# A change to a kernel

A Trainium2 kernel in raw Bass. Each change is traced through the code before it is run; then its result is given, and at the end why.

## The inputs

From the reference program:

~~~python
D_MODEL = 1024
BATCH = 1
SEQ = 512
DEPTH = 2
DEC_BATCH = 8
DEC_SEQ = 4
PAST_LEN = 4096
PAGE_SIZE = 128
BR_W = D_MODEL // 2
N_BRANCH = 3
A_HD = 64
A_HEADS = BR_W // A_HD
LORA_W = 64
LORA_A = 64
LORA_G = 128
A_COLS = 3 * BR_W + LORA_W + LORA_A + LORA_G
B_HD = 128
B_HEADS = BR_W // B_HD
C_HD = 128
C_HEADS = BR_W // C_HD
B_COLS = 4 * BR_W
C_COLS = 4 * BR_W
GATE_COLS = N_BRANCH * D_MODEL
IN_COLS = A_COLS + B_COLS + C_COLS + GATE_COLS
D_FF = ((8 * D_MODEL // 3 + 255) // 256) * 256
CHUNK = 64
RMS_EPS = 1e-6
RWKV_GN_EPS = 64e-5
GN_EPS = 1e-5
F_FLOOR = 1e-30
ROPE_BASE = 10000.0
kernel_name = "hybrid_rwkv7_retnet_hgrn2_step"
_drawn_inputs = setup_inputs
def setup_inputs(seed: int = 0) -> dict:
    key = jax.random.key(seed)
    ks = iter(jax.random.split(key, 32))
    nrm = lambda shape, s: jax.random.normal(next(ks), shape, jnp.float32) * s
    return {
        "x_prompt": nrm((BATCH, SEQ, D_MODEL), 1.0),
        "x_sample": nrm((DEC_BATCH, DEC_SEQ, D_MODEL), 1.0),
        "state_rwkv_shift": nrm((DEPTH, DEC_BATCH, A_COLS), 1.0),
        "state_rwkv_wkv": nrm((DEPTH, DEC_BATCH, A_HEADS, A_HD, A_HD), 0.3),
        "state_ret": nrm((DEPTH, DEC_BATCH, B_HEADS, B_HD, B_HD), 0.3),
        "state_hgrn": nrm((DEPTH, DEC_BATCH, C_HEADS, C_HD, C_HD), 0.3),
        "norm_mix": 1.0 + nrm((DEPTH, D_MODEL), 0.02),
        "w_in": nrm((DEPTH, D_MODEL, IN_COLS), D_MODEL ** -0.5),
        "rwkv_mu": jax.random.uniform(next(ks), (DEPTH, A_COLS), jnp.float32),
        "rwkv_w0": jax.random.uniform(next(ks), (DEPTH, BR_W), jnp.float32, -6.0, -1.0),
        "rwkv_w2": nrm((DEPTH, LORA_W, BR_W), 0.5 * LORA_W ** -0.5),
        "rwkv_a0": nrm((DEPTH, BR_W), 0.1),
        "rwkv_a2": nrm((DEPTH, LORA_A, BR_W), LORA_A ** -0.5),
        "rwkv_g2": nrm((DEPTH, LORA_G, BR_W), LORA_G ** -0.5),
        "rwkv_kk": 0.85 + nrm((DEPTH, BR_W), 0.02),
        "rwkv_ka": 1.0 + nrm((DEPTH, BR_W), 0.02),
        "rwkv_rk": nrm((DEPTH, BR_W), 0.1),
        "rwkv_ln_w": 1.0 + nrm((DEPTH, BR_W), 0.02),
        "rwkv_ln_b": nrm((DEPTH, BR_W), 0.02),
        "ret_gn": 1.0 + nrm((DEPTH, BR_W), 0.02),
        "hgrn_lb": nrm((DEPTH, BR_W), 1.0),
        "hgrn_gn": 1.0 + nrm((DEPTH, BR_W), 0.02),
        "w_branch": nrm((DEPTH, N_BRANCH, BR_W, D_MODEL), BR_W ** -0.5),
        "w_out": nrm((DEPTH, D_MODEL, D_MODEL), D_MODEL ** -0.5),
        "norm_ffn": 1.0 + nrm((DEPTH, D_MODEL), 0.02),
        "w_ffn_in": nrm((DEPTH, D_MODEL, 2 * D_FF), D_MODEL ** -0.5),
        "w_ffn_out": nrm((DEPTH, D_FF, D_MODEL), D_FF ** -0.5),
        "norm_final": 1.0 + nrm((D_MODEL,), 0.02),
    }
def setup_inputs(seed=0):
    import zlib
    import numpy as np
    out = dict(_drawn_inputs(seed))
    spreads = {}
    factors = {'rwkv_ln_w': 6.6,
     'rwkv_ln_b': 6.302,
     'ret_gn': 5.977,
     'hgrn_gn': 5.64,
     'norm_ffn': 2.704,
     'norm_final': 3.098}
    for name, (base, spread) in spreads.items():
        noise = np.random.default_rng([zlib.crc32(name.encode()), seed]).standard_normal(out[name].shape)
        drawn = base * np.exp(spread * noise) if base else spread * noise
        out[name] = __import__('jax').numpy.asarray(drawn.astype(out[name].dtype))
    for name, factor in factors.items():
        out[name] = (out[name] * factor).astype(out[name].dtype)
    return out
~~~

## The kernel

This version passes the check below. Parts that the changes do not touch are left out, as marked.

~~~python
from contextlib import ExitStack
import concourse.bass as bass
from concourse import mybir
import math
import numpy as np
F32 = mybir.dt.float32
F32R = mybir.dt.float32r
ACT = mybir.ActivationFunctionType
ALU = mybir.AluOpType
P = 128
D = 1024
KD = D // P
SEQ, DEC_B, DEC_T = 512, 8, 4
DEC = DEC_B * DEC_T
TOK = SEQ + DEC
HT = TOK // 2
DEPTH, STAGES = 2, 4
HD = 64
NC = TOK // HD + 1
TOKP = NC * HD
C = 128
BR_W = 512
FF_T = 22
GROUPS, PER = 3, 3
UPW = 1 + SEQ + DEC_B * (1 + DEC_T)
# ... lines 26 to 31 left out
X_READY = 2 * KD + 1
LEVELS = [1, 2, 4, 8, 16, 32, 64]
class Turns:
# ... lines 35 to 46 left out
    def place(self, phase, use):
        return self.at[phase, use][0]
    def earlier(self, layer, phase, i, use):
# ... lines 50 to 56 stand in the diff
B_AND_C = ["B_sc", "B_kt", "A_var", "C_sc0", "B_kv", "C_sc1", "B_dkv", "C_sc2", "C_sc3", "C_sc4", "B_mean", "C_sc5",
           "B_var", "C_sc6", "C_sc7", "C_kt", "C_kv", "C_dkv", "C_var"]
Q_JOBS = ["zw", "za", "zg", "ss"] + SMALL_A + B_AND_C
P_HEAD = [("B0", 1), ("B1", 0), ("G0", 1), ("B2", 0), ("B3", 1), ("C0", 0), ("C1", 1), ("C2", 0), ("A_out", 1), ("C3", 0)]
NEXT = ["N0", "N1", "N2"]
# ... lines 62 to 71 left out
def stage_jobs(ph):
    return [(n, f"P{i}") for n, i in P_HEAD + P_TAIL[ph]] + [(n, f"Q{i % 2}") for i, n in enumerate(Q_JOBS)]
MERGE = [f"b{u}{c}" for u in range(2) for c in range(3)]
# ... lines 75 to 81 stand in the diff
    ("out", KD // 2, [("t0", "P0"), ("t1", "P1")]),
    ("norm2", 1, [("sum", "Q1")]),
    ("ffn1", FF_T // 2, [("g0", "P0"), ("u0", "Q0"), ("g1", "P1"), ("u1", "Q1")]),
    ("ffn2", 2, [("o0", "P0"), ("o1", "P1"), ("o2", "Q0"), ("o3", "Q1")]),
# ... lines 86 to 96 left out
    ("last", 1, [(n, (i + 1) % RING) for i, n in enumerate(tiles_of("last"))]),
# ... lines 98 to 102 left out
def in_halves(uses, before):
    return [(use + half, 2 * ((before + t) % 2) + h) for t, use in enumerate(uses) for h, half in enumerate("ab")]
SPLIT_HERE = ("lora", "first", "stage", "last")
SPLIT_TURNS = Turns([
    ("lora", 1, in_halves(["t0", "t1"], 0)),
    ("first", 1, in_halves(NEXT, 2)),
# ... lines 109 to 117 stand in the diff
PRODUCTS = """par shift_diff shout xm0 xm1 xm2 pads xv_pads kkr sq floor ln rn kk kt k2 beta bsum dc dca ea er ek pc
 ar_a ar_r bt ktl bonus n16 l lo t1 nl4 l8
 sdec um vm A_sq A_rstd A_n A_y2 A_o
 B_g B_c0 B_c1 B_rot B_q B_k B_qd B_vm B_s B_sq B_rstd B_n B_o
 C_g C_f0 C_f C_k0 C_qp C_tot C_vm C_s C_dk C_sq C_rstd C_n C_o C_lvl C_add""".split()
def trunk(nc, A, OUT, XD):
    with ExitStack() as ctx:
# ... lines 125 to 130 left out
        def blocks(v, n):
            return v.rearrange("p (a b) -> p a b", b=n)
# ... lines 133 to 144 left out
        K = {n: sb("c_" + n, *s) for n, s in CONST_SHAPES.items()}
# ... lines 146 to 151 left out
        SHOUTL = sb("SHOUTL", DEPTH, 2, 1 + DEC_B)
# ... lines 153 to 155 left out
        LP = sb("LP", 2 * KD + 2)
        RCJ = sb("RCJ", RC_W)
        LWJ = sb("LWJ", 3, P)
        TW = sb("TW", TOK)
        TG = sb("TG", TOK)
        UBR = sb_split("UBR", 3 * TOK + 640)
        UB = sb("UB", 3 * TOK + 640)
# ... lines 163 to 166 left out
        WORKN, ON = 18400, 3 * STAGES * TOK
        BIGR = sb_split("BIGR", ON + WORKN)
        BIG = sb("BIG", ON + WORKN)
# ... lines 170 to 172 left out
        def carve(*shape):
# ... lines 174 to 178 left out
                return v.rearrange("p (a b) -> p a b", b=shape[1])
            if len(shape) == 3:
                return v.rearrange("p (a b c) -> p a b c", b=shape[1], c=shape[2])
# ... lines 182 to 187 stand in the diff
        NR = carve(NC, 2 * HD)
        AK = carve(NC, 2 * HD)
        LF = carve(NC, HD)
        at[0] = 6 * UPW
        XM = carve(3, TOKP)
        T = [carve(TOK) for _ in range(6)]
        AR_AT = at[0]
        AR = carve(NC, 2, HD)
        BT = carve(NC, HD)
        KT = carve(NC, HD)
# ... lines 198 to 219 left out
        TMP = [carve(TOK), FG]
# ... lines 221 to 248 left out
        RSTD = UB[:, 0:TOK]
# ... lines 250 to 259 left out
        split_used = [sem(f"w_split_used{s}") for s in range(4)]
        rows_high, rows_split = sem("rows_high"), sem("rows_split")
        plain_high, plain_split, lr_scaled = sem("plain_rows_high"), sem("plain_rows_split"), sem("lora_scaled")
        par_loaded = sem("par_loaded")
        S = {n: sem(n) for n in PRODUCTS}
        go, dve_go, pool_go = sem("pe_waits_passed"), sem("dve_waits_passed"), sem("pool_waits_passed")
        sp_go = sem("sp_waits_passed")
        act_done, dve_done = sem("act_section_done"), sem("dve_section_done")
        x_stored, x_back = [sem(f"x{h}_in_dram") for h in range(2)], sem("x_back_from_dram")
        first_loaded, loaded, large_loaded = (sem(n) for n in ("first_inputs_loaded", "small_constants", "large_constants"))
# ... lines 270 to 276 left out
        lr_up, lr_diff, lr_mix, lr_act = (sem(n) for n in ("lora_up", "lora_diff", "lora_mix", "lora_act"))
# ... lines 278 to 280 left out
        x_ready, f_sig, f_gated = sem("x_updated"), sem("f_sigmoid"), sem("f_gated")
        out_sems = {n: sem("st_" + n) for n in OUT}
        block = ctx.enter_context(nc.Block())
        def wait_full(e, l, ph, i, use):
            n = PSUM_TURNS.place(ph, use)
            e.wait_ge(full[n], PSUM_TURNS.earlier(l, ph, i, use) + 1)
            return ps[n]
        def wait_emptied(e, l, ph, i, use):
            e.wait_ge(emptied[PSUM_TURNS.place(ph, use)], PSUM_TURNS.earlier(l, ph, i, use) + 2)
        def wait_free(e, l, ph, i, use):
            n = PSUM_TURNS.place(ph, use)
            e.wait_ge(emptied[n], PSUM_TURNS.earlier(l, ph, i, use) + 1)
# ... lines 293 to 302 left out
        def _(sp):
            sp.dma_start(PAR[:], A["par"]).then_inc(par_loaded, 16)
            for dst, n in ((X, "x"), (K["mean128"], "mean128"), (K["eps"], "eps"), (LPAR[:, 0:DEPTH], "lpar"), (SHINL, "shinl")):
                sp.dma_start(dst[:], A[n]).then_inc(first_loaded, 16)
            sp.wait_ge(first_loaded, 16 * N_FIRST)
            def load(l, ph, i, use, src, n=1024):
                s = RING_TURNS.place(ph, use)
                if ph in SPLIT_HERE and (ph, use) not in FIRST_FOUR:
                    half = use + "b"
                    sp.wait_ge(split_used[SPLIT_TURNS.place(ph, half)], SPLIT_TURNS.earlier(l, ph, i, half))
                elif ph in SPLIT_HERE:
                    sp.wait_ge(used[s], l * USED_TURNS.total[s] + 1)
# ... lines 315 to 330 stand in the diff
                load_lwj(l * STAGES)
                sp.sem_inc(sp_go, 1)
                def stage(j, last):
                    ph, turn = ("last", 0) if last else ("stage", j)
                    it = sp.snap(l * STAGES + j)
# ... lines 336 to 347 left out
                sp.sem_inc(sp_go, 1)
                stage(STAGES - 1, True)
                for s, use in enumerate(MERGE):
                    if s < 3:
                        tile = tiles_of("last")[s - 3] + "b"
                        sp.wait_ge(split_used[SPLIT_TURNS.place("last", tile)], SPLIT_TURNS.earlier(l, "last", 0, tile) + 2)
                        sp.sem_inc(sp_go, 1)
                    load(l, "merge", 0, use, A["w_br"][bass.ds(l * N_GATES + s, 1)], 512)
                    if s == 3:
                        sp.wait_ge(act_done, l * 8 + 9)
                        sp.wait_ge(dve_done, l * 8 + 9)
                        sp.sem_inc(sp_go, 1)
# ... lines 360 to 362 left out
                sp.sem_inc(sp_go, 1)
                with sp.Fori(1, KD // 2) as i:
                    for s, use in enumerate(MERGE):
                        load(l, "merge", i, use, A["w_br"][bass.ds(l * N_GATES + i * 6 + s, 1)], 512)
                with sp.Fori(0, KD // 2) as i:
                    for t in range(2):
                        load(l, "out", i, f"t{t}", A["w_out"][bass.ds(l * 8 + i * 2 + t, 1)])
                with sp.Fori(0, FF_T // 2) as i:
# ... lines 371 to 379 stand in the diff
            sp.dma_start(OUT["sh"], SHOUT[:]).then_inc(out_sems["sh"], 16)
            sp.wait_ge(lr_up, DEPTH)
            sp.dma_start(OUT["shl"], SHOUTL[:]).then_inc(out_sems["shl"], 16)
            sp.wait_ge(out_sems["y"], 16)
            sp.wait_ge(out_sems["sh"], 16)
            sp.wait_ge(out_sems["shl"], 16)
# ... lines 386 to 394 stand in the diff
            pool.dma_start(GF[:], A["gf"]).then_inc(large_loaded, 16)
            def split_columns(l, ph, i, use, src, high, low, name=None):
                name = name or use
                q, turn = SPLIT_TURNS.place(ph, name), SPLIT_TURNS.earlier(l, ph, i, name)
                pool.wait_ge(landed[RING_TURNS.place(ph, use)], (RING_TURNS.earlier(l, ph, i, use) + 1) * 16)
                pool.wait_ge(split_used[q], turn + 1)
                pool.sem_inc(pool_go, 1)
                pool.tensor_scalar(high, src, 1.0, 0.0, ALU.mult, ALU.add).then_inc(high_part[q], 1)
                pool.wait_ge(high_part[q], turn + 1)
                pool.tensor_tensor(low, src, high, ALU.subtract).then_inc(split[q], 1)
                pool.wait_ge(split[q], turn + 1)
            def split_half(l, ph, i, use, half):
                s, name = RING_TURNS.place(ph, use), use + "ab"[half]
                here = slice(512 * half, 512 * half + 512)
                split_columns(l, ph, i, use, W[:, s, here], WS[:, SPLIT_TURNS.place(ph, name)], WR[:, s, here], name)
            def split_halves(l, ph, i, uses):
# ... lines 411 to 420 stand in the diff
                split_halves(l, "first", 0, NEXT[2:])
                pool.wait_ge(loaded, 16 * N_SMALL)
                pool.wait_ge(large_loaded, 16 * N_LARGE)
                pool.sem_inc(pool_go, 1)
                def stage(j, last):
# ... lines 426 to 431 left out
                    def add_level(n):
# ... lines 433 to 437 left out
                        pool.tensor_tensor(att[:, 0:SEQ], att[:, 0:SEQ], tmp[:, 0:SEQ], ALU.add).then_inc(S["C_add"], 1)
# ... lines 439 to 443 left out
                    pool.sem_inc(pool_go, 1)
                    pool.dma_start(SD[:], A["s_wkv"][bass.ds(it, 1)].rearrange("a p n -> p (a n)")).then_inc(sd_in["A"], 16)
# ... lines 446 to 451 left out
                    pool.tensor_tensor(blocks(QD[:, SEQ:TOK], 4), blocks(BQ[:, SEQ:TOK], 4),
                                       bc(RCJ[:, RC_QD + C:RC_QD + C + 4], 1, DEC_B), ALU.mult).then_inc(S["B_qd"], 1)
# ... lines 454 to 456 left out
                    pool.sem_inc(pool_go, 1)
                    pool.dma_start(SDN["B"], A["s_ret"][bass.ds(it, 1)].rearrange("a p n -> p (a n)")).then_inc(sd_in["B"], 16)
                    pool.dma_start(SDN["C"], A["s_hg"][bass.ds(it, 1)].rearrange("a p n -> p (a n)")).then_inc(sd_in["C"], 16)
# ... lines 460 to 477 left out
                pool.sem_inc(pool_go, 1)
                stage(STAGES - 1, True)
                def split_weights(ph, i, use, n=1024):
                    s = RING_TURNS.place(ph, use)
                    high, low = (v[:, 0:n] for v in SW[SPLIT_TURNS.place(ph, use)])
                    split_columns(l, ph, i, use, W[:, s, 0:n], high, low)
                    pool.sem_inc(used[s], 1)
                split_weights("merge", 0, "b00", 512)
                pool.wait_ge(act_done, l * 8 + 9)
# ... lines 487 to 493 stand in the diff
                with pool.Fori(1, KD // 2) as i:
                    for use in MERGE:
                        split_weights("merge", i, use, 512)
                with pool.Fori(0, KD // 2) as i:
                    for t in range(2):
                        split_weights("out", i, f"t{t}")
                with pool.Fori(0, FF_T // 2) as i:
# ... lines 501 to 511 stand in the diff
            unreleased = []
            def release():
# ... lines 514 to 523 left out
            def weights_split(l, ph, i, use):
                q = SPLIT_TURNS.place(ph, use)
                pe.wait_ge(split[q], SPLIT_TURNS.earlier(l, ph, i, use) + 1)
# ... lines 527 to 538 left out
            def project_step(l, ph, i, use, k, high=HH, low=HL1):
                b = wait_free(pe, l, ph, i, use) if k == 0 else ps[PSUM_TURNS.place(ph, use)]
                half = use + "ab"[k // 4]
                q = SPLIT_TURNS.place(ph, half)
                if k % 4 == 0:
                    pe.wait_ge(split[q], SPLIT_TURNS.earlier(l, ph, i, half) + 1)
                w = (WS[:, q, (k % 4) * P:(k % 4 + 1) * P], WR[:, RING_TURNS.place(ph, use), k * P:(k + 1) * P])
                mm = three_products(b, w, high[:, k], low[:, k], k == 0, k == KD - 1)
                if k == 3:
                    mm.then_inc(split_used[q], 1)
# ... lines 549 to 555 left out
            def norm(l, ph, n):
                b = wait_free(pe, l, ph, 0, "sum")
                pe.wait_ge(sq_used, (n + 1) * KD + 2)
                for a in range(2):
                    mm = pe.matmul(b[:, a, 0:HT], K["mean128"][:], SUM[:, a * HT:(a + 1) * HT], start=True, stop=True)
                mm.then_inc(fullof(ph, "sum"), 1)
            def square(l, ph, turn, use, weights, src):
                b = wait_free(pe, l, ph, turn, use)
                for a in range(2):
                    mm = pe.matmul(b[:, a, 0:HT], weights, src[:, a * HT:(a + 1) * HT], start=True, stop=True)
                mm.then_inc(fullof(ph, use), 1)
            def heads(out, a, b, start=True, stop=True):
                for h in range(2):
                    q = slice(HD * h, HD * h + HD)
                    mm = pe.matmul(out[q], a[q], b[q], start=start, stop=stop, skip_group_check=True)
# ... lines 571 to 579 stand in the diff
                            project_step(l, "lora", 0, f"t{t}", k, TH, TL)
                pe.sem_inc(go, 1)
                pe.wait_ge(loaded, 16 * N_SMALL)
# ... lines 583 to 590 left out
                def stage(j, last):
# ... lines 592 to 595 left out
                    pe.wait_ge(lr_act, l * 2 + 2)
# ... lines 597 to 606 left out
                    def fill(a, b):
                        for n in range(a, b):
                            project_step(l, ph, turn, FILL[ph][n // KD], n % KD)
# ... lines 610 to 615 left out
                    def job(use):
                        b = wait_free(pe, l, ph, turn, use)
                        pe.sem_inc(go, 1)
                        return b
                    def filled(use, mm):
                        mm.then_inc(fullof(ph, use), 1)
# ... lines 622 to 628 left out
                    for g in GR:
                        b = job(f"score{g}")
                        for i in range(PER):
                            c = PER * g + i
                            ar = AR[:, c].rearrange("p a b -> p (a b)")
# ... lines 634 to 641 stand in the diff
                            c = PER * g + i
# ... lines 643 to 656 stand in the diff
                        b = job(f"I1{g}")
                        for i in range(PER):
                            c = PER * g + i
                            heads(b[:, 0, 128 * i:128 * i + 64], L16[:, c], N16[:, c])
# ... lines 661 to 665 left out
                    for g in GR:
                        after(f"I1{g}")
                        pe.wait_ge(S["t1"], it * GROUPS + (g + 1))
# ... lines 669 to 902 left out
                def ffn1(i, first):
# ... lines 904 to 910 left out
                with pe.Fori(0, 2) as half:
                    def ffn2(i, first, last):
                        for t in range(2):
# ... lines 914 to 916 left out
                            for o in range(4):
                                if first and t == 0:
                                    wait_free(pe, l, "ffn2", half, f"o{o}")
# ... lines 920 to 922 left out
                                if last and t == 1 and o < 3:
                                    mm.then_inc(fullof("ffn2", f"o{o}"), 1)
                            mm.then_inc(split_used[q], 1)
                            if last and t == 1:
                                pe.wait_ge(split_used[q], SPLIT_TURNS.earlier(l, "ffn2", n, "t1") + 2)
                                pe.sem_inc(fullof("ffn2", "o3"), 1)
# ... lines 929 to 935 left out
        def _(act):
# ... lines 937 to 943 left out
            def copy(l, ph, i, use, dst, src, **kw):
                wait_full(act, l, ph, i, use)
                act.activation(dst, src, kw.pop("func", ACT.Copy), **kw).then_inc(emptyof(ph, use), 1)
            def square(n, k, t):
                act.wait_ge(sq_used, n * KD + k + 1)
                act.activation(SQ[t].unsqueeze(1), X[:, bass.ds(k, 1)], ACT.Square).then_inc(sq_done, 1)
            def norm(l, ph):
                b = wait_full(act, l, ph, 0, "sum")
# ... lines 952 to 962 stand in the diff
                    wait_emptied(act, l, ph, i, use)
                act.sem_inc(up_written, 1)
            def plain_rows(k):
                act.activation(TH[:, k], X[:, k], ACT.Copy, scale=LP[:, k:k + 1]).then_inc(plain_high, 1)
            act.wait_ge(lp_ready, 1)
# ... lines 968 to 973 stand in the diff
                for k in range(KD):
# ... lines 975 to 998 stand in the diff
                    it1 = act.snap(it + 1)
                    def taken(use, dst, src, **kw):
                        act.activation(dst, src, kw.pop("func", ACT.Copy), **kw).then_inc(emptyof(ph, use), 1)
# ... lines 1002 to 1008 left out
                    def evacuate(n, t):
                        U_ = UB if n == "B" else UC
                        b = wait_full(act, l, ph, turn, f"{n}{t}")
                        dst = halves(U_[:, t * TOK:(t + 1) * TOK])
                        if t == 2:
                            act.activation(dst, pair(b), ACT.Sigmoid).then_inc(S[n + "_g"], 1)
                        else:
                            taken(f"{n}{t}", dst, pair(b), func=ACT.Sigmoid if n == "C" and t == 1 else ACT.Copy)
                    def values(n):
                        U_ = UB if n == "B" else UC
                        b = wait_full(act, l, ph, turn, f"{n}_vt")
                        act.activation(U_[:, 3 * TOK:3 * TOK + SEQ], b[:, 0], ACT.Copy)
                        taken(f"{n}_vt", U_[0:DEC, 3 * TOK + SEQ:3 * TOK + SEQ + P], b[0:DEC, 1, 0:P])
# ... lines 1022 to 1041 left out
                    act.activation(T[4], T[5], ACT.Exp, scale=-DECAY).then_inc(S["er"], 1)
                    act.wait_ge(S["er"], it1)
                    act.activation(T[5], T[5], ACT.Exp, scale=DECAY).then_inc(S["ek"], 1)
# ... lines 1045 to 1057 stand in the diff
                        taken(f"I1{g}", NL2[:, c:c + PER], b[:, 0, 0:384].rearrange("p (a b d) -> p a b d", b=2, d=HD))
                    evacuate("C", 0)
                    def halves_swapped(n):
                        u = (BQ, BK)[n]
                        wait_emptied(act, l, ph, turn, f"B{n}")
                        act.activation(T[4][0:HD], u[HD:P], ACT.Copy)
                        act.activation(T[4][HD:P], u[0:HD], ACT.Copy).then_inc(S[f"B_c{n}"], 1)
                    act.wait_ge(S["ar_r"], it1)
                    halves_swapped(0)
                    for g in GR:
# ... lines 1068 to 1070 left out
                        act.activation(NL4[:, c:c + m], b[:, 0, 0:128 * m].rearrange("p (a b d) -> p a b d", b=2, d=HD), ACT.Copy).then_inc(S["nl4"], 1)
                    for g in GR:
# ... lines 1073 to 1077 left out
                        act.activation(L8[:, c:c + m], blocks(b[:, 0, 0:HD * m], HD), ACT.Copy).then_inc(S["l8"], 1)
# ... lines 1079 to 1106 left out
                    act.dma_start(OUT["wkv_p"][bass.ds(it, 1)].rearrange("a p n -> p (a n)"), SOUT).then_inc(out_sems["wkv_p"], 16)
                    wait_emptied(act, l, ph, turn, "S8")
                    act.dma_start(OUT["wkv_s"][bass.ds(it, 1)].rearrange("a p n -> p (a n)"), SDO_A).then_inc(out_sems["wkv_s"], 16)
# ... lines 1110 to 1177 left out
                def merged(i, last):
                    for u in range(2):
                        for c in range(3):
                            s = 3 * u + c
                            act.wait_ge(gate_in[s], (l * (KD // 2) + i) * 16 + 16)
                            act.activation(SG[:, s], SG[:, s], ACT.Sigmoid).then_inc(gate_ready, 1)
                        act.wait_ge(m_add, l * KD + 2 * i + u + 2)
                        high(HH[:, bass.ds(2 * i + u, 1)], M[:, bass.ds(2 * i + u, 1)])
                        for s in () if last else range(3 * u, 3 * u + 3):
                            act.dma_start(SG[:, s], GD[bass.ds((i + 1) * 6 + s, 1)].rearrange("a p n -> p (a n)")).then_inc(gate_in[s], 16)
# ... lines 1188 to 1194 left out
                for k in range(KD):
                    act.wait_ge(x_ready, X_READY + l * 2 * KD + k + 1)
                    act.activation(H2H[:, k], X[:, k], ACT.Copy, scale=LP[:, KD + k:KD + k + 1]).then_inc(rows_high, 1)
                    square(2 * l + 1, k, k % 2)
                norm(l, "norm2")
                with act.Fori(0, FF_T // 2) as i:
                    for t in range(2):
                        wait_emptied(act, l, "ffn1", i, f"g{t}")
                        wait_free(act, l, "ffn1", i, f"u{t}")
                        act.activation(SQ[t], AG[t][:], ACT.Sigmoid).then_inc(f_sig, 1)
                def high_rows(half, i):
                    for t in range(2):
                        act.wait_ge(split_used[SPLIT_TURNS.place("ffn2", f"t{t}")], SPLIT_TURNS.earlier(l, "ffn2", half * (FF_T // 2) + i, f"t{t}") + 1)
                        high(FH[:, t:t + 1], FF[:, bass.ds(2 * i + t, 1)])
                for t in range(2):
                    wait_emptied(act, l, "ffn1", 0, f"u{t}")
                    high(FH[:, t:t + 1], FF[:, t:t + 1])
                wait_emptied(act, l, "ffn1", FF_T // 2 - 1, "u0")
                wait_emptied(act, l, "ffn1", FF_T // 2 - 1, "u1")
# ... lines 1214 to 1217 left out
                for k in range(4):
                    high_rows(1, k + 1)
                    act.wait_ge(x_ready, X_READY + l * 2 * KD + KD + k + 1)
                    plain_rows(k)
# ... lines 1222 to 1230 stand in the diff
            dve.wait_ge(par_loaded, 16)
            for s in (dve_done, m_add):
                dve.sem_inc(s, 1)
            dve.sem_inc(x_ready, X_READY)
            dve.sem_inc(sq_used, 2)
            tt, stt = dve.tensor_tensor, dve.scalar_tensor_tensor
# ... lines 1237 to 1260 left out
            def add_square(n, k, t):
                dve.wait_ge(sum_clear, n + 1)
                dve.wait_ge(sq_used, n * KD + k + 2)
                dve.wait_ge(sq_done, n * KD + k + 1)
                tt(SUM, SUM, SQ[t], ALU.add).then_inc(sq_used, 1)
            def plain_low(n, k):
                dve.wait_ge(plain_high, n * KD + k + 1)
                stt(TL[:, k], X[:, k], LP[:, k:k + 1], TH[:, k], ALU.mult, ALU.subtract).then_inc(plain_split, 1)
            def layer_params(n):
                dve.tensor_copy(LP[:], LPAR[:, bass.ds(n, 1)]).then_inc(lp_ready, 1)
                dve.wait_ge(lp_ready, n + 1)
            dve.wait_ge(first_loaded, 16 * N_FIRST)
            layer_params(0)
            clear_sum()
# ... lines 1275 to 1280 stand in the diff
            def norm(l, gain, rows, parts, stored=None):
                dve.wait_ge(rstd_ready, 2 * l + 1)
                def low_part(k):
                    if stored is not None:
                        dve.wait_ge(x_stored[k // 4], stored)
                    low(l, rows + k, parts[:, k], NT[k % 2], HH[:, k])
                for k in range(KD):
                    if k > 1:
                        low_part(k - 2)
                        dve.wait_ge(rows_split, l * ROWS_N + rows + k - 1)
                    stt(NT[k % 2], X[:, k], gain[:, k:k + 1], RSTD[:], ALU.mult, ALU.mult).then_inc(h_ready, 1)
# ... lines 1292 to 1325 stand in the diff
                def stage(j, last):
                    ph, turn = ("last", 0) if last else ("stage", j)
                    it = dve.snap(l * STAGES + j)
                    it1 = dve.snap(it + 1)
# ... lines 1330 to 1333 left out
                    def filled(use):
                        return wait_full(dve, l, ph, turn, use)
# ... lines 1336 to 1340 left out
                    dve.tensor_copy(RCJ[:], K["rc"][:, bass.ds(j, 1)]).then_inc(S["par"], 1)
                    w(S["par"])
                    dve.wait_ge(up_written, it1)
                    shift(3, SHIN[:, bass.ds(it, 1)].rearrange("p a b c -> p (a b) c"),
                          SHOUT[:, bass.ds(it, 1)].rearrange("p a b c -> p (a b) c")).then_inc(S["shout"], 1)
                    w(S["shout"])
                    tt(DFF[:, 1:3 * UPW], UPF[:, 0:3 * UPW - 1], UPF[:, 1:3 * UPW], ALU.subtract).then_inc(S["shift_diff"], 1)
                    w(S["shift_diff"])
                    dve.wait_ge(lr_act, l * 2 + 2)
# ... lines 1350 to 1352 left out
                    dve.tensor_scalar(T[3], XM[:, 1, 0:TOK], par(KK), None, ALU.mult).then_inc(S["kkr"], 1)
# ... lines 1354 to 1358 left out
                    dve.memset(KT[:, 8, DEC:HD], 0.0).then_inc(S["pads"], 1)
                    dve.memset(XM[:, 2, TOK:TOKP], 0.0).then_inc(S["xv_pads"], 1)
                    after("za")
                    w(S["sq"])
                    dve.tensor_scalar(T[5], T[1], par(KA), par(KA1), ALU.mult, ALU.add).then_inc(S["kt"], 1)
                    w(S["kt"])
                    tt(XM[:, 1, 0:TOK], XM[:, 1, 0:TOK], T[5], ALU.mult).then_inc(S["k2"], 1)
# ... lines 1366 to 1373 left out
                    dve.tensor_tensor_scan(T[4], K["reset"][:], T[0], 0.0, ALU.mult, ALU.add).then_inc(S["bsum"], 1)
# ... lines 1375 to 1377 left out
                    tt(blocks(T[5][:, SEQ:TOK], 4), blocks(T[4][:, SEQ:TOK], 4), bc(T[4][:, SEQ + 3:TOK:4], 2, 4),
                       ALU.subtract).then_inc(S["dc"], 1)
# ... lines 1380 to 1413 left out
                    for g in GR:
                        c = PER * g
                        b = filled(f"score{g}")
                        for n, dst in ((0, NR), (1, AK)):
                            src = blocks(b[:, n, 0:384], 128)
# ... lines 1419 to 1426 left out
                    for g in GR:
                        c = PER * g
                        b = filled(f"L{g}")
                        src = blocks(b[:, 0, 0:192], HD)
# ... lines 1431 to 1503 left out
                    def level(n):
# ... lines 1505 to 1519 left out
                        dst = TMP[n % 2] if n else att
# ... lines 1521 to 1611 left out
                def add_to_x(ph, i, use, tile):
                    b = wait_full(dve, l, ph, i, use)
                    x = X[:, bass.ds(tile, 1)].rearrange("p a (b c) -> p (a b) c", c=HT)
                    tt(x, x, pair(b), ALU.add).then_inc(emptyof(ph, use), 1)
                    wait_emptied(dve, l, ph, i, use)
                    dve.sem_inc(x_ready, 1)
# ... lines 1618 to 1620 left out
                for k in range(KD):
# ... lines 1622 to 1625 left out
                    stt(HL[:, k], X[:, k], LP[:, KD + k:KD + k + 1], H2H[:, k], ALU.mult, ALU.subtract).then_inc(rows_split, 1)
# ... lines 1627 to 1632 left out
                def gated(i, last):
                    for t in range(2):
                        n = l * FF_T + 2 * i + t
                        b = wait_full(dve, l, "ffn1", i, f"g{t}")
                        tt(halves(AG[t][:]), halves(RSTD[:]), pair(b), ALU.mult).then_inc(emptyof("ffn1", f"g{t}"), 1)
                        wait_emptied(dve, l, "ffn1", i, f"g{t}")
# ... lines 1639 to 1641 left out
                        tt(SQ[t], SQ[t], RSTD[:], ALU.mult).then_inc(f_gated, 1)
# ... lines 1643 to 1645 left out
                        b = wait_full(dve, l, "ffn1", i, f"u{t}")
                        tt(FF[:, bass.ds(2 * i + t, 1)].rearrange("p a (b c) -> p (a b) c", c=HT), halves(SQ[t][:]), pair(b),
                           ALU.mult).then_inc(emptyof("ffn1", f"u{t}"), 1)
# ... lines 1649 to 1662 left out
                for k in range(4):
                    low_rows(1, k + 1)
                    plain_low(l + 1, k)
                    add_square(2 * l + 2, k, k % 2)
                dve.sem_inc(dve_go, 1)
# ... lines 1668 to 1675 stand in the diff
RC_M, RC_MD, RC_QD, RC_KD, RC_G, RC_W = 0, 128, 160, 292, 294, 296
CONST_SHAPES = {
    "eye128": (P,), "eye64": (HD,), "heads1": (P,), "headsmean": (P,), "mean128": (P,),
    "eps": (3,), "lnhalf": (1,), "cos": (TOK,), "sin": (TOK,), "reset": (TOK,), "mnr": (2, 128), "ml": (2, HD),
# ... lines 1680 to 1682 left out
CONST_ORDER = list(CONST_SHAPES)
LARGE = ["cos", "sin", "reset", "hm", "rc"]
# ... lines 1685 to 1689 left out
def constants():
# ... lines 1691 to 1695 left out
    k["eps"] = np.tile(np.array([1e-6, 64e-5, 1e-5], f), (P, 1))
# ... lines 1697 to 1734 left out
def layout(x):
# ... lines 1736 to 1743 left out
    lora = 3 * BR_W
    a["w_lora"] = np.stack([tile(wi, lora), tile(wi, lora + P)], 1).reshape(DEPTH * 2, P, 1024)
# ... lines 1746 to 1753 left out
    g0 = a_cols + 4096
# ... lines 1755 to 1766 left out
    mu = x["rwkv_mu"]
# ... lines 1768 to 1782 left out
    for n, src in (("s_ret", "state_ret"), ("s_hg", "state_hgrn")):
# ... lines 1784 to 1789 left out
def kernel(**inputs):
# ... lines 1791 to 1803 left out
    shift = np.concatenate([sh, shl], 2)
# ... lines 1805 to 1812 left out
~~~

## The check

Each version is built for the chip and then run in the instruction-level simulator with its race detector on. The run must end, and the outputs must be finite and agree with the reference within bounds. A version can fail by a data race, a semaphore race, a deadlock, NaN or inf, wrong values, a read of memory that it has not written, or a refusal by the build. The simulator fills memory that was never written with NaN and refuses most reads of bytes that still belong to an earlier tile.

## Change 1, to the kernel above

~~~diff
--- before.py
+++ after.py
@@ -50,7 +50,7 @@
         place, before, inside, per = self.at[phase, use]
         return layer * self.total[place] + i * per + (before + inside)
 GR = range(GROUPS)
-SMALL_A = ([f"score{g}" for g in GR] + [f"L{g}" for g in GR] + ["B_vt"] + [f"tok{g}" for g in GR]
+SMALL_A = ([f"{n}{g}" for g in GR for n in ("score", "tok")] + [f"L{g}" for g in GR] + ["B_vt"]
            + [f"I1{g}" for g in GR] + ["bonus"] + [f"{n}{g}" for n in ("I2", "I3", "I4", "M1") for g in GR]
            + [f"{n}{g}" for n in ("M2", "M3", "M4", "WQ") for g in GR]
            + [f"{n}{c}" for c in range(8) for n in ("U", "S")] + ["XT", "U8", "C_vt", "S8", "A_mean"])
@@ -75,7 +75,7 @@
 PSUM_TURNS = Turns([
     ("norm1", 1, [("sum", "Q0")]),
     ("lora", 1, [("t0", "P0"), ("t1", "P1")]),
-    ("first", 1, [("N0", "P0"), ("N1", "P1"), ("N2", "P0")]),
+    ("first", 1, [("N0", "P0"), ("N1", "P1"), ("N2", "Q1")]),
     ("stage", STAGES - 1, stage_jobs("stage")),
     ("last", 1, stage_jobs("last")),
     ("merge", KD // 2, [(n, ("P0", "P1", "Q0")[i % 3]) for i, n in enumerate(MERGE)]),
@@ -109,9 +109,9 @@
     ("stage", STAGES - 1, in_halves(tiles_of("stage"), 5)),
     ("last", 1, in_halves(tiles_of("last"), 5)),
     ("merge", KD // 2, [(n, i % 3) for i, n in enumerate(MERGE)]),
-    ("out", KD // 2, [("t0", 2), ("t1", 1)]),
-    ("ffn1", FF_T // 2, [("g0", 2), ("u0", 1), ("g1", 2), ("u1", 1)]),
-    ("ffn2", FF_T, [("t0", 3), ("t1", 1)]),
+    ("out", KD // 2, [("t0", 1), ("t1", 2)]),
+    ("ffn1", FF_T // 2, [("g0", 1), ("u0", 2), ("g1", 1), ("u1", 2)]),
+    ("ffn2", FF_T, [("t0", 1), ("t1", 3)]),
 ])
 ROWS = {"H1": 0, "O": KD, "M": KD + 12, "H2": 2 * KD + 12, "FF": 3 * KD + 12}
 ROWS_N = 3 * KD + 12 + 2 * FF_T
@@ -182,6 +182,8 @@
             return v
         UPF = WORK[:, WORKN - 3 * UPW:]
         UP = UPF.rearrange("p (a b) -> p a b", b=UPW)
+        UPLF = BIG[:, 15000:15000 + 2 * UPW]
+        UPL = UPLF.rearrange("p (a b) -> p a b", b=UPW)
         DFF = carve(3 * UPW)
         DF = DFF.rearrange("p (a b) -> p a b", b=UPW)
         at[0] = 0
@@ -315,16 +317,20 @@
                 else:
                     sp.wait_ge(used[s], USED_TURNS.earlier(l, ph, i, use) + 1)
                 sp.dma_start(W[:, s, 0:n], src.rearrange("a p n -> p (a n)")).then_inc(landed[s], 16)
+            for t in range(2):
+                load(0, "lora", 0, f"t{t}", A["w_lora"][t:t + 1])
+            for n in CONST_ORDER:
+                if n not in LARGE + ["mean128", "eps"]:
+                    sp.dma_start(K[n][:], A[n]).then_inc(loaded, 16)
             sp.sem_inc(sp_go, 1)
             with sp.Fori(0, DEPTH) as l:
-                for t in range(2):
-                    load(l, "lora", 0, f"t{t}", A["w_lora"][bass.ds(l * 2 + t, 1)])
+                for p, use in enumerate(NEXT[:2]):
+                    load(l, "first", 0, use, A["w_stage"][bass.ds(l * STAGES * 11 + p, 1)])
                 for h in range(2):
                     sp.wait_ge(x_ready, X_READY + l * 2 * KD - 4 + 4 * h)
                     sp.sem_inc(sp_go, 1)
                     sp.dma_start(XD[:, 4 * h:4 * h + 4], X[:, 4 * h:4 * h + 4]).then_inc(x_stored[h], 16)
-                for p, use in enumerate(NEXT):
-                    load(l, "first", 0, use, A["w_stage"][bass.ds(l * STAGES * 11 + p, 1)])
+                load(l, "first", 0, NEXT[2], A["w_stage"][bass.ds(l * STAGES * 11 + 2, 1)])
                 def load_lwj(n):
                     sp.dma_start(LWJ[:], A["lw"][bass.ds(n, 1)].rearrange("a p n -> p (a n)")).then_inc(lwj_in, 16)
                 sp.wait_ge(act_done, l * 8 + 1)
@@ -371,9 +377,16 @@
                     for t in range(2):
                         load(l, "ffn1", i, f"g{t}", A["w_f1"][bass.ds(l * 44 + i * 4 + 2 * t, 1)])
                         load(l, "ffn1", i, f"u{t}", A["w_f1"][bass.ds(l * 44 + i * 4 + 2 * t + 1, 1)])
-                with sp.Fori(0, FF_T) as i:
+                def second_matrix(i):
                     for t in range(2):
                         load(l, "ffn2", i, f"t{t}", A["w_f2"][bass.ds(l * 2 * FF_T + i * 2 + t, 1)], 512)
+                with sp.Fori(0, FF_T - 3) as i:
+                    second_matrix(i)
+                for t in range(2):
+                    load(l + 1, "lora", 0, f"t{t}", A["w_lora"][bass.ds(l * (2 - 2 * DEPTH) + (2 * DEPTH - 2 + t), 1)])
+                sp.sem_inc(sp_go, 1)
+                with sp.Fori(FF_T - 3, FF_T) as i:
+                    second_matrix(i)
             sp.wait_ge(h_ready, (DEPTH + 1) * KD)
             sp.dma_start(OUT["y"], H[:]).then_inc(out_sems["y"], 16)
             sp.wait_ge(S["shout"], DEPTH * STAGES)
@@ -386,9 +399,6 @@
         @block.gpsimd
         def _(pool):
             pool.wait_ge(first_loaded, 16 * N_FIRST)
-            for n in CONST_ORDER:
-                if n not in LARGE + ["mean128", "eps"]:
-                    pool.dma_start(K[n][:], A[n]).then_inc(loaded, 16)
             for n in LARGE:
                 pool.dma_start(K[n][:], A[n]).then_inc(large_loaded, 16)
             pool.dma_start(SHIN[:], A["shin"]).then_inc(large_loaded, 16)
@@ -411,10 +421,15 @@
                 for use in uses:
                     for half in range(2):
                         split_half(l, ph, i, use, half)
-            with pool.Fori(0, DEPTH) as l:
+            def rank_halves(n):
                 for half in range(2):
                     for use in ("t0", "t1"):
-                        split_half(l, "lora", 0, use, half)
+                        if half == 1 and use == "t0":
+                            pool.wait_ge(split_used[3], SPLIT_TURNS.earlier(n, "lora", 0, "t1b") + 1)
+                        split_half(n, "lora", 0, use, half)
+            rank_halves(0)
+            pool.sem_inc(pool_go, 1)
+            with pool.Fori(0, DEPTH) as l:
                 for half in range(2):
                     for use in NEXT[:2]:
                         split_half(l, "first", 0, use, half)
@@ -487,7 +502,7 @@
                 pool.wait_ge(dve_done, l * 8 + 9)
                 pool.sem_inc(pool_go, 1)
                 split_weights("merge", 0, "b01", 512)
-                pool.wait_ge(split_used[3], SPLIT_TURNS.earlier(l, "ffn2", 0, "t0") + 1)
+                pool.wait_ge(split_used[3], SPLIT_TURNS.earlier(l, "ffn2", 0, "t1") + 1)
                 for use in MERGE[2:]:
                     split_weights("merge", 0, use, 512)
                 pool.sem_inc(pool_go, 1)
@@ -501,11 +516,14 @@
                     for t in range(2):
                         split_weights("ffn1", i, f"g{t}")
                         split_weights("ffn1", i, f"u{t}")
+                split_weights("ffn2", 0, "t0", 512)
                 pool.wait_ge(split_used[2], (l + 1) * SPLIT_TURNS.total[2] + 1)
+                split_weights("ffn2", 0, "t1", 512)
                 pool.sem_inc(pool_go, 1)
-                with pool.Fori(0, FF_T) as i:
+                with pool.Fori(1, FF_T) as i:
                     for t in range(2):
                         split_weights("ffn2", i, f"t{t}", 512)
+                rank_halves(l + 1)
         @block.tensor
         def _(pe):
             pe.wait_ge(first_loaded, 16 * N_FIRST)
@@ -571,9 +589,9 @@
                 return mm
             with pe.Fori(0, DEPTH) as l:
                 for half in range(2):
+                    if half:
+                        norm(l, "norm1", 2 * l)
                     for t in range(2):
-                        if half and t:
-                            norm(l, "norm1", 2 * l)
                         for k in range(4 * half, 4 * half + 4):
                             if t == 0:
                                 pe.wait_ge(plain_split, l * KD + k + 1)
@@ -634,8 +652,12 @@
                             heads(b[:, 0, 128 * i:128 * i + 128], BT[:, c], ar)
                             mm = heads(b[:, 1, 128 * i:128 * i + 128], KT[:, c], ar)
                         filled(f"score{g}", mm)
-                        if g == 1:
-                            fill(1, 3)
+                        b = job(f"tok{g}")
+                        for i in range(PER):
+                            c = PER * g + i
+                            for n, src in enumerate((AR[:, c, 0], BT[:, c], KT[:, c], XM[:, 2, HD * c:HD * c + HD])):
+                                mm = heads(b[:, n // 2, (n % 2) * 192 + HD * i:(n % 2) * 192 + HD * i + HD], src, K["eye64"])
+                        filled(f"tok{g}", mm)
                     for g in GR:
                         b = job(f"L{g}")
                         for i in range(PER):
@@ -643,14 +665,7 @@
                             mm = heads(b[:, 0, HD * i:HD * i + HD], AR[:, c, 0], BT[:, c])
                         filled(f"L{g}", mm)
                     value_tokens("B", UB[:, 3 * TOK:])
-                    for g in GR:
-                        b = job(f"tok{g}")
-                        for i in range(PER):
-                            c = PER * g + i
-                            for n, src in enumerate((AR[:, c, 0], BT[:, c], KT[:, c], XM[:, 2, HD * c:HD * c + HD])):
-                                mm = heads(b[:, n // 2, (n % 2) * 192 + HD * i:(n % 2) * 192 + HD * i + HD], src, K["eye64"])
-                        filled(f"tok{g}", mm)
-                    fill(3, 4)
+                    fill(1, 4)
                     for g in GR:
                         pe.wait_ge(S["n16"], it * GROUPS + (g + 1))
                         pe.wait_ge(S["l"], it * GROUPS + (g + 1))
@@ -952,11 +967,11 @@
                 act.activation(halves(RSTD[:]), pair(b), ACT.Ln, scale=1.0 / KD, bias=K["eps"][:, 0:1]).then_inc(emptyof(ph, "sum"), 1)
                 wait_emptied(act, l, ph, 0, "sum")
                 act.activation(RSTD[:], RSTD[:], ACT.Exp, scale=-0.5).then_inc(rstd_ready, 1)
-            def spread(l, ph, i, t, use):
+            def spread(l, ph, i, t, use, up=UP):
                 b = wait_full(act, l, ph, i, use)
-                act.activation(UP[:, t, 1:1 + HT], b[:, 0, 0:HT], ACT.Copy)
-                act.activation(UP[:, t, 1 + HT:1 + SEQ], b[:, 1, 0:SEQ - HT], ACT.Copy)
-                act.activation(blocks(UP[:, t, 1 + SEQ:UPW], 5)[:, :, 1:5], blocks(b[:, 1, SEQ - HT:HT], 4),
+                act.activation(up[:, t, 1:1 + HT], b[:, 0, 0:HT], ACT.Copy)
+                act.activation(up[:, t, 1 + HT:1 + SEQ], b[:, 1, 0:SEQ - HT], ACT.Copy)
+                act.activation(blocks(up[:, t, 1 + SEQ:UPW], 5)[:, :, 1:5], blocks(b[:, 1, SEQ - HT:HT], 4),
                                ACT.Copy).then_inc(emptyof(ph, use), 1)
             def spread_done(l, ph, i):
                 for use in NEXT:
@@ -968,6 +983,10 @@
             for k in range(4):
                 plain_rows(k)
                 square(0, k, k % 2)
+            for k in range(4, KD):
+                square(0, k, k % 2)
+            for k in range(4, KD):
+                plain_rows(k)
             def high(v, src):
                 act.activation(v, src, ACT.Copy).then_inc(rows_high, 1)
             def high_h(n):
@@ -975,24 +994,20 @@
                     act.wait_ge(h_ready, n * KD + k + 1)
                     high(HH[:, k], NT[k % 2])
             with act.Fori(0, DEPTH) as l:
-                for k in range(4, KD):
-                    act.wait_ge(x_ready, X_READY + l * 2 * KD + k - 7)
-                    plain_rows(k)
-                    square(2 * l, k, k % 2)
                 norm(l, "norm1")
                 for t in range(2):
                     act.wait_ge(dve_done, l * 8 + 1)
-                    spread(l, "lora", 0, t, f"t{t}")
+                    spread(l, "lora", 0, t, f"t{t}", UPL)
                 high_h(l)
-                act.wait_ge(lr_mix, l * 2 + 2)
-                act.activation(TW[0:64], XM[0:64, 0, 0:TOK], ACT.Tanh)
-                act.activation(TW[64:128], XM[64:128, 0, 0:TOK], ACT.Copy).then_inc(lr_act, 1)
-                act.activation(TG[:], XM[:, 1, 0:TOK], ACT.Sigmoid).then_inc(lr_act, 1)
                 act.wait_ge(loaded, 16 * N_SMALL)
                 act.wait_ge(large_loaded, 16 * N_LARGE)
                 for t in range(3):
                     spread(l, "first", 0, t, f"N{t}")
                 spread_done(l, "first", 0)
+                act.wait_ge(lr_mix, l * 2 + 2)
+                act.activation(TW[0:64], XM[0:64, 0, 0:TOK], ACT.Tanh)
+                act.activation(TW[64:128], XM[64:128, 0, 0:TOK], ACT.Copy).then_inc(lr_act, 1)
+                act.activation(TG[:], XM[:, 1, 0:TOK], ACT.Sigmoid).then_inc(lr_act, 1)
                 def stage(j, last):
                     ph, turn = ("last", 0) if last else ("stage", j)
                     it = act.snap(l * STAGES + j)
@@ -1045,13 +1060,13 @@
                     gate(0)
                     evacuate("B", 2)
                     evacuate("B", 3)
-                    values("B")
                     for g in GR:
                         c = PER * g
                         b = wait_full(act, l, ph, turn, f"tok{g}")
                         for n in range(2):
                             ins = act.activation(TK[:, 2 * n:2 * n + 2, c:c + PER], b[:, n, 0:384].rearrange("p (a b d) -> p a b d", a=2, d=HD), ACT.Copy)
                         ins.then_inc(emptyof(ph, f"tok{g}"), 1)
+                    values("B")
                     for g in GR:
                         c = PER * g
                         b = wait_full(act, l, ph, turn, f"I1{g}")
@@ -1222,9 +1237,11 @@
                     square(2 * l + 2, k, k % 2)
                 with act.Fori(5, FF_T // 2) as i:
                     high_rows(1, i)
-            for k in range(4, KD):
-                act.wait_ge(x_ready, X_READY + DEPTH * 2 * KD + k - 7)
-                square(2 * DEPTH, k, k % 2)
+                for k in range(4, KD):
+                    act.wait_ge(x_ready, X_READY + l * 2 * KD + KD + k + 1)
+                    square(2 * l + 2, k, k % 2)
+                for k in range(4, KD):
+                    plain_rows(k)
             norm(DEPTH, "norm1")
         @block.vector
         def _(dve):
@@ -1275,6 +1292,10 @@
             for k in range(4):
                 plain_low(0, k)
                 add_square(0, k, k % 2)
+            for k in range(4, KD):
+                add_square(0, k, k % 2)
+            for k in range(4, KD):
+                plain_low(0, k)
             def low(l, n, v, src, high):
                 dve.wait_ge(rows_high, l * ROWS_N + n + 1)
                 tt(v, src, high, ALU.subtract).then_inc(rows_split, 1)
@@ -1292,34 +1313,31 @@
                 dve.wait_ge(h_ready, l * KD + KD)
                 low_part(KD - 2)
                 low_part(KD - 1)
-            def mix(t, dst, mu, sem_):
-                stt(dst[:, 0:SEQ], DF[:, t, 1:1 + SEQ], mu, UP[:, t, 1:1 + SEQ], ALU.mult, ALU.add)
-                a, b = (blocks(v[:, t, 1 + SEQ:UPW], 5)[:, :, 1:5] for v in (DF, UP))
+            def mix(t, dst, mu, sem_, up=UP):
+                stt(dst[:, 0:SEQ], DF[:, t, 1:1 + SEQ], mu, up[:, t, 1:1 + SEQ], ALU.mult, ALU.add)
+                a, b = (blocks(v[:, t, 1 + SEQ:UPW], 5)[:, :, 1:5] for v in (DF, up))
                 stt(blocks(dst[:, SEQ:TOK], 4), a, mu, b, ALU.mult, ALU.add).then_inc(sem_, 1)
-            def shift(n, before, last):
-                dve.memset(UP[:, 0:n, 0:1], 0.0)
-                dve.tensor_copy(UP[:, 0:n, 1 + SEQ:UPW:5], before)
-                dve.tensor_copy(last[:, :, 0:1], UP[:, 0:n, SEQ:SEQ + 1])
-                return dve.tensor_copy(last[:, :, 1:1 + DEC_B], UP[:, 0:n, 1 + SEQ + 4:UPW:5])
+            def shift(n, before, last, up=UP):
+                dve.memset(up[:, 0:n, 0:1], 0.0)
+                dve.tensor_copy(up[:, 0:n, 1 + SEQ:UPW:5], before)
+                dve.tensor_copy(last[:, :, 0:1], up[:, 0:n, SEQ:SEQ + 1])
+                return dve.tensor_copy(last[:, :, 1:1 + DEC_B], up[:, 0:n, 1 + SEQ + 4:UPW:5])
             with dve.Fori(0, DEPTH) as l:
-                for k in range(4, KD):
-                    plain_low(l, k)
-                    add_square(2 * l, k, k % 2)
                 norm(l, LP[:, 0:KD], ROWS["H1"], HL1, l * 16 + 16)
                 wait_emptied(dve, l, "lora", 0, "t0")
                 wait_emptied(dve, l, "lora", 0, "t1")
                 for t in range(2):
-                    tt(UP[:, t, 1:1 + SEQ], UP[:, t, 1:1 + SEQ], RSTD[:, 0:SEQ], ALU.mult).then_inc(lr_scaled, 1)
-                    drawn = blocks(UP[:, t, 1 + SEQ:UPW], 5)[:, :, 1:5]
+                    tt(UPL[:, t, 1:1 + SEQ], UPL[:, t, 1:1 + SEQ], RSTD[:, 0:SEQ], ALU.mult).then_inc(lr_scaled, 1)
+                    drawn = blocks(UPL[:, t, 1 + SEQ:UPW], 5)[:, :, 1:5]
                     tt(drawn, drawn, blocks(RSTD[:, SEQ:TOK], 4), ALU.mult).then_inc(lr_scaled, 1)
                 dve.wait_ge(lr_scaled, l * 4 + 4)
                 shift(2, SHINL[:, bass.ds(l, 1)].rearrange("p a b c -> p (a b) c"),
-                      SHOUTL[:, bass.ds(l, 1)].rearrange("p a b c -> p (a b) c")).then_inc(lr_up, 1)
+                      SHOUTL[:, bass.ds(l, 1)].rearrange("p a b c -> p (a b) c"), UPL).then_inc(lr_up, 1)
                 dve.wait_ge(lr_up, l + 1)
-                tt(DFF[:, 1:2 * UPW], UPF[:, 0:2 * UPW - 1], UPF[:, 1:2 * UPW], ALU.subtract).then_inc(lr_diff, 1)
+                tt(DFF[:, 1:2 * UPW], UPLF[:, 0:2 * UPW - 1], UPLF[:, 1:2 * UPW], ALU.subtract).then_inc(lr_diff, 1)
                 dve.wait_ge(lr_diff, l + 1)
                 for t in range(2):
-                    mix(t, XM[:, t], LP[:, 2 * KD + t:2 * KD + t + 1], lr_mix)
+                    mix(t, XM[:, t], LP[:, 2 * KD + t:2 * KD + t + 1], lr_mix, UPL)
                 dve.wait_ge(loaded, 16 * N_SMALL)
                 dve.wait_ge(large_loaded, 16 * N_LARGE)
                 dve.sem_inc(dve_go, 1)
@@ -1668,8 +1686,10 @@
                 with dve.Fori(5, FF_T // 2) as i:
                     low_rows(1, i)
                 add_outputs(1)
-            for k in range(4, KD):
-                add_square(2 * DEPTH, k, k % 2)
+                for k in range(4, KD):
+                    add_square(2 * l + 2, k, k % 2)
+                for k in range(4, KD):
+                    plain_low(l + 1, k)
             dve.wait_ge(rstd_ready, 2 * DEPTH + 1)
             for k in range(KD):
                 stt(H[:, k], X[:, k], GF[:, k:k + 1], RSTD[:], ALU.mult, ALU.mult).then_inc(h_ready, 1)
~~~

### Trace

1. Hunks in order.
 - `SMALL_A`: the Q-bank jobs become score0, tok0, score1, tok1, score2, tok2, L0..2, B_vt.
 - `PSUM_TURNS`: `N2` moves from P0 to Q1.
 - `SPLIT_TURNS`: out, ffn1 and ffn2 exchange split slots.
 - `UPLF`: new view, BIG columns 15000 to 16106.
 - SP: layer 0 lora loads and small constants go ahead of the loop. N0 and N1 load before the X stores. The next layer's lora loads follow ffn2 iteration 18.
 - Pool: constants removed; `rank_halves(0)` added before the loop and `rank_halves(l + 1)` at the layer end; slot 3 wait renamed; first ffn2 pair peeled.
 - PE: `norm` precedes the second half; tok moves beside score; `fill(1, 4)` replaces two fills.
 - ACT: lora spreads into `UPL`; first spreads precede `lr_mix`; squares and plain rows 4..7 move to the previous layer's end; tok evacuation precedes `values("B")`.
 - DVE: the matching `UPL` and `plain_low`/`add_square` moves.

2. Q-bank parity. `Q{i % 2}` gives zw Q0, za Q1, zg Q0, ss Q1, score0 Q0, tok0 Q1, score1 Q0, tok1 Q1, score2 Q0, tok2 Q1, L0 Q0, L1 Q1, L2 Q0, B_vt Q1. PE issues in exactly that order. score1 needs DVE to empty score0, and tok1 needs ACT to empty tok0. Could ACT be stuck ahead of tok0? It first does `gate(0)`, `evacuate("B", 2)` and `evacuate("B", 3)`. Under the old list B_vt was Q0 and tok1 Q0, so PE already needed `values("B")`, behind those same evacuations, with fill step 3 not yet issued. Those tiles therefore did not depend on fill step 3. Afterwards `values("B")` waits for B_vt, which needs L1 emptied by DVE. No cycle appears.

3. tok operands: `AR[:, c, 0]`, `BT`, `KT`, `XM[:, 2]`, `K["eye64"]`. The first three are score operands too. The XM pads increment `xv_pads`; the PE waits ahead of the score loop are left out, so what covers the pads cannot be quoted. On the write side, `TK` is now written earlier than the DVE score and L evacuations. Its address lies in left-out lines. This ordering stays an open risk without a printed conflict.

4. N2 on Q1. `wait_free`, `wait_full` and `wait_emptied` all derive counts from `Turns`, so Q1's per-layer total grows everywhere. ffn2's o3 precedes N2 and za follows it on PE, matching the table order. `spread_done` waits for N2's emptying. That closes the move.

5. Split slots. lora is t0a 0, t0b 1, t1a 2, t1b 3; ffn2 is now t0 1, t1 3. `rank_halves(l + 1)` calls `split_columns`, which waits `split_used[q] >= turn + 1`. Slots 1 and 3 therefore wait for the last ffn2 t0 and t1 reads. Do slots 0 and 2 run too early over shared bytes? The peeled code keeps `pool.wait_ge(split_used[2], (l + 1) * SPLIT_TURNS.total[2] + 1)` before ffn2's first t1, so every slot 2 use has ended. t0b additionally waits for slot 3. The old wait stood before the slot 3 user, and the new one does also; the peeled t0 uses slot 1 alone. The merge wait now names ffn2 `t1`, which is slot 3, so its count is of the right slot. The definition of `SW` is left out; the added waits fit an overlap of SW slots 2 and 3 with `WS`.

6. SP prefetch. At l = 0, `l * (2 - 2 * DEPTH) + (2 * DEPTH - 2 + t)` is 2 + t; at l = 1 it is t. Both are inside the four rows of `w_lora`. The second is a spare copy, matched by `rank_halves(2)`, which no PE work reads. The wait is `used[s] >= l * USED_TURNS.total[s] + 1` if lora is in `FIRST_FOUR`. Would this block SP before ffn2 iterations 19 to 21? Only if ffn2's two ring slots include lora's. The ring table is left out. `N2`'s wait is consistent with four ring slots: N2b has split turn 2, so `split_used[1] >= 2` means t0b was consumed. With two uses, ffn2 occupies at most two slots; which two is not printed. A hang is possible here but not shown.

7. Norm sums. Initial `sq_used` is 2. ACT square k = 4 waits for 5, reached after adds 0..2, so buffer 0 is free; the DVE add waits for 6. After eight adds it is 10, and PE's norm wait `(n + 1) * KD + 2` is 10. At the layer end, `X_READY + l * 2 * KD + KD + k + 1` equals the old value for layer l + 1, 16l + k + 9 above X_READY. The last layer uses norm number 4, matching `norm(DEPTH, "norm1")`. Plain rows 4..7 follow rows 0..3, so `plain_high` and `plain_split` stay at k + 1. The last layer's surplus rows use the same LP column block as the existing `plain_low(l + 1, k)` of rows 0..3.

8. PE order for lora. The first half needs plain rows 0..3; the norm then needs squares 0..7, which ACT and DVE finish before plain rows 4..7. None of those waits on PE's second half. No deadlock arises from moving the norm.

9. `UPL` coverage: UPW is 553. Spread writes 1..512 and four of each five decode columns; `shift` writes column 0 and the fifth. All of 0..1105 is written before the difference reads it, with `lr_scaled` and `lr_up` between. ACT's writes reach DVE through `wait_emptied` for t0 and t1. The first spreads now write UP during the lora work, but every lora read uses `UPL`, so removing that order is covered. BIG's tail offset is not printed. If WORK starts at ON = 6528, UPL covers WORK 8472 to 9578, inside AR and BT (8310 to 10038), written later in the stage. If WORK starts at 0, it ends at 16106, below UP at 16741. Neither case meets XM or DFF. Other views there are unseen.

10. `lr_act` now comes after `up_written`. DVE's stage needs `up_written`, writes UP and DFF, and then waits `lr_act >= l * 2 + 2` before mixing over XM. ACT's wait on `lr_mix` depends only on earlier DVE work. TW and TG thus read XM safely, with no cycle.

11. Constants on SP: each of the former pool transfers still adds 16 to `loaded`, and consumers wait for the whole count. The Trainium skill's DMA page bars casts on this path; `mean128` and `eps` already pass from `A` into K through SP. Nothing shown needs a cast.

12. The riskiest access is the UPL view, closed by `wait_emptied` for t0 and t1, `dve.wait_ge(lr_scaled, l * 4 + 4)`, `lr_up` and `lr_act` for the printed readers. The ring placement and the TK aliasing remain unseen. No printed line leads to a failure; the forecast is a pass.

Verdict before the run: it passes the check (chance of passing: 75 in 100).

### Result

The version passed the check. It also gave the right result on a Trainium2 chip.

## Why change 1 passed

A near version deadlocked:

~~~text
DeadlockException: Deadlock detected!
simulate(): machine quiescent with 20 timeline(s) still parked — deadlock:
  Core 0: PE waits for PL, PL waits for SP, SP waits for PE.
  The program has branches, so an instruction said to be still to come may never run.
  Core 0: PE is stuck at I-2363 (Matmult, kernel.py:538): w_split0 (Sem120) is 43 an
~~~

From that version to this one:

~~~diff
--- before.py
+++ after.py
@@ -325,5 +325,4 @@
             sp.sem_inc(sp_go, 1)
             with sp.Fori(0, DEPTH) as l:
-                other = sp.snap(2 * DEPTH - 2 - l * 2)
                 for p, use in enumerate(NEXT[:2]):
                     load(l, "first", 0, use, A["w_stage"][bass.ds(l * STAGES * 11 + p, 1)])
@@ -384,4 +383,6 @@
                 with sp.Fori(0, FF_T - 3) as i:
                     second_matrix(i)
+                for t in range(2):
+                    load(l + 1, "lora", 0, f"t{t}", A["w_lora"][bass.ds(l * (2 - 2 * DEPTH) + (2 * DEPTH - 2 + t), 1)])
                 sp.sem_inc(sp_go, 1)
                 with sp.Fori(FF_T - 3, FF_T) as i:
~~~

The fragile place is the hand-off of the rank tiles to the next layer. Pool's `rank_halves(l + 1)` ends each trip, and `split_columns` first does `pool.wait_ge(landed[...], (RING_TURNS.earlier(l, ph, i, use) + 1) * 16)`. Before the loop SP loads the tiles for layer 0 only, so each trip needs its own load. That is `load(l + 1, "lora", 0, f"t{t}", ...)`, after the loop `sp.Fori(0, FF_T - 3)`. It takes rows 2 and 3 at l = 0 and 0 and 1 at l = 1; the second pair feeds the unused `rank_halves(2)`.

The near version lacks those two loads; its removed `other` line issues no load. Its message fits: "PL waits for SP" is Pool on `landed`, and "PE is stuck" on `w_split0`, likely slot 0, where `t0a` lies. "SP waits for PE" is likely the N2 load, whose `N2b` wait needs `split_used[1]` from `t0b`. The message prints neither of those two waits.

The rule comes from the code: every `landed` wait needs a load in SP's order that does not itself wait on what follows from it. The passing run shows that the prefetch's own wait is met before the last three ffn2 trips.

The trace in hindsight. The forecast was right. Step 6 decided most: it found the load, its rows and its wait, but never tied the load to the `landed` wait in `rank_halves`, and left a hang open; the passing run settles that doubt. Step 3 is false in "`TK` is now written earlier than the DVE score and L evacuations": scores 0, 1 and 2 share Q0, so tok2 is filled only after score0 and score1 are emptied, and tok1 only after score0. Step 2 considers only fill step 3, though steps 1 and 2 are the ones that moved; all have `n // KD` equal to 0 and complete no tile. Steps 3, 6 and 9 rest partly on left-out lines.

To carry over. When a load is moved across a loop's layers ahead of its consumer, match each trip's `landed` wait with a load that SP issues before any wait depending on that consumer, including the last, unused copy.
